# Encoder layer: retention and gated mixing, cross-attention, and Strassen-type gated FFN

A Trainium2 kernel in Tile, and a series of changes to it. Each change is traced through the code, then its result is given.

The kernel normalises and projects 12 row tiles of 128, mixes them by retention heads and a gating unit, applies cross-attention over a memory, and ends with a gated FFN in seven block products per matrix pair. Most fp32 operands are split into a high and a low `F32R` part, and `mm3` multiplies them in three TensorE passes into PSUM. SBUF is cut by hand into large one-slot tiles whose 1024-column units go round in `Ring` objects, while PSUM has four `mm` and four `sm` banks. Side work sits in Python generators in `side`; each `advance()` writes the next segment of every generator into the program. The framework derives the waits from the program order of accesses, and a new tile of a tag gets the slot only when every access to the old tile is done.

## The inputs

The reference program's inputs, by name, type and shape:

~~~text
x_prompt: float32 [1, 512, 1024]
x_sample: float32 [1, 1024, 1024]
mem_prompt: float32 [1, 256, 1024]
mem_sample: float32 [1, 256, 1024]
norm_w: float32 [1, 7, 1024]
w_in: float32 [1, 1024, 3072]
ret_log_gamma: float32 [1, 2, 4]
ret_gn_w: float32 [1, 512]
sgu_norm_w: float32 [1, 512]
sgu_w: float32 [1, 4, 128, 128]
sgu_b: float32 [1, 4, 128]
w_out: float32 [1, 1024, 1024]
xa_wq: float32 [1, 1024, 1024]
xa_wkv: float32 [1, 1024, 2048]
xa_wo: float32 [1, 1024, 1024]
ffn_w_gu: float32 [1, 1024, 5632]
ffn_w_down: float32 [1, 2816, 1024]
~~~

## The kernel

This version passes the check below.

~~~python
import math
from collections import deque
from contextlib import ExitStack
import numpy as np
import concourse.bass as bass
from concourse import mybir
from concourse.masks import make_identity
from concourse._compat import with_exitstack
F32 = mybir.dt.float32
F32R = mybir.dt.float32r
AF = mybir.ActivationFunctionType
ALU = mybir.AluOpType
AX = mybir.AxisListType
P = 128
D = 1024
KT = D // P
NT = 12
SEQS = ((0, 4), (4, 8))
NF = 22
EPS = 1e-6
NP = 11
HALF = 3 * P
PRE_MIX, POST_MIX, PRE_XA, POST_XA, MEM, PRE_FFN, POST_FFN = range(7)
S_RET = 128.0 ** -0.5
S_XA = 256.0 ** -0.5
C_COS, C_SIN, C_P1, C_P2, C_COL = 0, 512, 1536, 1664, 1792
C_W = 1796
S_GN, S_SB, S_NW, S_W = 0, 4, 8, 8 + 7 * KT
class Part:
    def __init__(self, tiles):
        self.tiles = tiles
        self.units = [t[:, i * D : (i + 1) * D] for t in tiles for i in range(3)]
        self.free_ = deque(self.units)
    def alloc(self):
        u = self.free_.popleft()
        u_owner[id(u)] = (self, u)
        return u
u_owner = {}
def free(*units):
    for u in units:
        u_owner.pop(id(u))[0].free_.append(u)
class Ring:
    def __init__(self, slots):
        self.slots = slots
        self.i = -1
    def next(self):
        self.i = (self.i + 1) % len(self.slots)
        return self.slots[self.i]
def carve(units, *specs):
    room = [[u, 0] for u in units]
    out = []
    for w, n in specs:
        slots = []
        for _ in range(n):
            r = next(r for r in room if r[1] + w <= D)
            slots.append(r[0][:, r[1] : r[1] + w])
            r[1] += w
        out.append(Ring(slots))
    return out
@with_exitstack
def encoder_kernel(ctx: ExitStack, tc, x, xTp, xTs, mem, memT, norm_w, w_in, lg, small, sgu_nw, sgu_wT,
                   w_out, wq, wk, wv, wo, wgu, wd, cst, out_p, out_s):
    nc = tc.nc
    V, A, G, T = nc.vector, nc.scalar, nc.gpsimd, nc.tensor
    cpool = ctx.enter_context(tc.tile_pool(name="cpool", bufs=1))
    psp = ctx.enter_context(tc.tile_pool(name="psp", bufs=4, space=bass.MemoryType.PSUM))
    dram = ctx.enter_context(tc.tile_pool(name="dram", bufs=1, space=bass.MemoryType.DRAM))
    n_tag = [0]
    def big(tag, dtype):
        n_tag[0] += 1
        return cpool.tile([P, 3 * D], dtype, tag=tag, name=f"{tag}_{n_tag[0]}")
    RA, RB, RC, RX = (Part([big(f"{n}{i}", F32R) for i in range(3)]) for n in ("ra", "rb", "rc", "rx"))
    FA, FB, FC, FD, FE = (Part([big(n, F32)]) for n in ("fa", "fb", "fc", "fd", "fe"))
    def const(shape, name):
        return cpool.tile(shape, F32, tag=name, name=name)
    def mm():
        return psp.tile([P, 512], F32, tag="mm", name="mm")
    def sm():
        return psp.tile([P, 512], F32, tag="sm", name="sm")
    mixT = [dram.tile([P, KT, P], F32, tag=f"mixT{t}", name=f"mixT{t}") for t in range(NT)]
    oT = [dram.tile([P, KT, P], F32, tag=f"oT{b}", name=f"oT{b}") for b in range(NT)]
    x1d = [dram.tile([P, D], F32, tag=f"x1d{t}", name=f"x1d{t}") for t in range(NT)]
    x2d = [dram.tile([P, D], F32, tag=f"x2d{t}", name=f"x2d{t}") for t in range(NT)]
    kTd = [dram.tile([P, 512], F32, tag=f"kTd{t}", name=f"kTd{t}") for t in range(KT)]
    rsd = dram.tile([4, P], F32, tag="rsd", name="rsd")
    vd = [dram.tile([P, D], F32, tag=f"vd{t}", name=f"vd{t}") for t in range(4)]
    ident = const([P, P], "ident")
    make_identity(nc, ident)
    sml = const([P, S_W], "sml")
    lgt = const([P, 8], "lgt")
    neg_half = const([P, NT], "neg_half")
    V.memset(neg_half, -0.5)
    rs_x = const([P, NT], "rs_x")
    rs_xa = const([P, NT], "rs_xa")
    raw = Ring(list(FA.units))
    def nw(n, k):
        return sml[:, S_NW + n * KT + k : S_NW + n * KT + k + 1]
    def f32(ap):
        return ap.bitcast(F32)
    def split(src, hi, lo):
        A.activation(hi, src, AF.Copy)
        V.tensor_tensor(lo, src, f32(hi), op=ALU.subtract)
    def split_scaled(src, sc, hi, lo):
        A.activation(hi, src, AF.Identity, scale=sc)
        V.scalar_tensor_tensor(lo, src, sc, f32(hi), op0=ALU.mult, op1=ALU.subtract)
    def pair(*parts):
        got = []
        for p in parts * 2:
            while p.free_ and len(got) < 2:
                got.append(p.alloc())
        return tuple(got)
    def load_split(src, to):
        r = raw.next()
        nc.sync.dma_start(r, src)
        split(r, *to)
        return tuple(to)
    def mm3(ps, a, b, first, last):
        T.matmul(ps, lhsT=a[0], rhs=b[0], start=first, stop=False)
        T.matmul(ps, lhsT=a[0], rhs=b[1], start=False, stop=False)
        T.matmul(ps, lhsT=a[1], rhs=b[0], start=False, stop=last)
    uid = [0]
    def tiny(w, tag, bufs=4):
        uid[0] += 1
        return cpool.tile([P, w], F32, tag=tag, name=f"{tag}_{uid[0]}", bufs=bufs)
    def rsqrt(out, ms):
        w = out.shape[-1]
        t = tiny(w, f"rq{w}")
        V.tensor_scalar_add(t, ms, EPS)
        G.tensor_tensor(out, t, neg_half[:, :w], op=ALU.pow)
    def rms_of(sums, out):
        t = tiny(1, "rm1")
        V.tensor_scalar(t, sums[:, 0:1], sums[:, 1:2], 1.0 / D, op0=ALU.add, op1=ALU.mult)
        rsqrt(out, t)
    side = []
    def advance():
        for g in list(side):
            if next(g, side) is side:
                side.remove(g)
    def drain():
        while side:
            advance()
    def half(units, k):
        s = slice((k % 2) * 512, (k % 2) * 512 + 512)
        hi, lo = units[k // 2]
        return hi[:, s], lo[:, s]
    def ksl(pair, k):
        s = slice(k * P, (k + 1) * P)
        return pair[0][:, s], pair[1][:, s]
    cB, cC, sinT = FB.units
    cosT = cB[:, 0:512]
    DT = [cB[:, 512 + h * P : 640 + h * P] for h in range(4)]
    swT = cC[:, 0:512]
    snB = cC[:, 512:1024]
    u_units = FC.units + FD.units
    u_t = [u_units[t // 2][:, (t % 2) * 512 : (t % 2) * 512 + 512] for t in range(NT)]
    wk_units = FE.units
    xp, xu, W = [], [], []
    def xTk(k, t):
        if t < 4:
            p, o = xp[k // 2], (k % 2) * 512 + t * P
        else:
            p, o = xu[k], (t - 4) * P
        return p[0][:, o : o + P], p[1][:, o : o + P]
    def load_pairs(src, n):
        out = []
        for i in range(4):
            r = raw.next()
            nc.sync.dma_start(r, src[i])
            hi, lo = pair(RA)
            for j in range(2):
                s = slice(j * 512, (j + 1) * 512)
                split_scaled(r[:, s], nw(n, 2 * i + j), hi[:, s], lo[:, s])
            out.append((hi, lo))
            yield out
    def z_half(ps, t, a):
        for k in range(4 * a, 4 * a + 4):
            mm3(ps, xTk(k, t), half(W, k), k == 0, k == KT - 1)
    nc.sync.dma_start(sml, small)
    steady = raw.slots
    raw.slots = steady + wk_units + u_units
    first = [mm() for _ in range(4)]
    for i in range(4):
        rx, rw = raw.next(), raw.next()
        ux, uw = pair(RA), pair(RX, RC)
        xp.append(ux)
        W.append(uw)
        for j in range(2) if i == 0 else (None,):
            s = slice(0, D) if j is None else slice(j * 512, (j + 1) * 512)
            nc.sync.dma_start(rx[:, s], xTp[i][:, s])
            nc.sync.dma_start(rw[:, s], w_in[0, i][:, s])
        for j in range(2):
            s, k = slice(j * 512, (j + 1) * 512), 2 * i + j
            split_scaled(rx[:, s], nw(PRE_MIX, k), ux[0][:, s], ux[1][:, s])
            split(rw[:, s], uw[0][:, s], uw[1][:, s])
            for t in range(4):
                mm3(first[t], xTk(k, t), half(W, k), k == 0, k == KT - 1)
    ss_x = const([P, NT], "ss_x")
    def x_stats(t0, t1):
        for t in range(t0, t1):
            r = raw.next()
            nc.sync.dma_start(r, x[t])
            A.activation(r, r, AF.Square, accum_out=ss_x[:, t : t + 1])
        s = slice(t0, t1)
        V.tensor_scalar_mul(ss_x[:, s], ss_x[:, s], 1.0 / D)
        rsqrt(rs_x[:, s], ss_x[:, s])
    def u_out(t, ps):
        A.activation(u_t[t], ps, AF.Gelu_apprx_tanh, scale=rs_x[:, t : t + 1])
    x_stats(0, 4)
    raw.slots, raw.i = steady + wk_units, -1
    for t in range(4):
        u_out(t, first[t])
    first = [mm() for _ in range(4)]
    for k in range(KT):
        r = raw.next()
        nc.sync.dma_start(r, xTs[k])
        hi, lo = pair(RB, RC)
        split_scaled(r, nw(PRE_MIX, k), hi, lo)
        xu.append((hi, lo))
        for i in range(4):
            mm3(first[i], xTk(k, 4 + i), half(W, k), k == 0, k == KT - 1)
    x_stats(4, 8)
    for i in range(4):
        u_out(4 + i, first[i])
    x_stats(8, NT)
    raw.slots, raw.i = steady, -1
    nc.sync.dma_start(swT, sgu_wT)
    nc.sync.dma_start(snB, sgu_nw.partition_broadcast(P))
    nc.sync.dma_start(cosT, cst[:, C_COS : C_COS + 512])
    nc.sync.dma_start(sinT, cst[:, C_SIN : C_SIN + 1024])
    nc.sync.dma_start(lgt, lg.partition_broadcast(P))
    colc = const([P, 4], "colc")
    nc.sync.dma_start(colc, cst[:, C_COL : C_COL + 4])
    ss_m = const([P, 4], "ss_m")
    rs_m = const([P, 4], "rs_m")
    def mem_stats():
        for t in range(4):
            r = raw.next()
            nc.sync.dma_start(r, mem[t])
            A.activation(r, r, AF.Square, accum_out=ss_m[:, t : t + 1])
            yield
        V.tensor_scalar_mul(ss_m, ss_m, 1.0 / D)
        rsqrt(rs_m, ss_m)
        nc.sync.dma_start(rsd.rearrange("t p -> p t"), rs_m)
    side.append(mem_stats())
    def chunk_tiles(c, tiles, post):
        if tiles[0] in (0, 8) and c < 5:
            chunk_tiles.pre = [load_split(w_in[c + 1, i], pair(RX, RC, RA)) for i in range(2)]
        for i, t in enumerate(tiles):
            ps = mm()
            z_half(ps, t, 0)
            if t == NT - 1:
                for p in W[0:2]:
                    free(*p)
                if c < 5:
                    chunk_tiles.pre += [load_split(w_in[c + 1, j], pair(RX, RC, RA)) for j in (2, 3)]
            advance()
            z_half(ps, t, 1)
            if t == NT - 1:
                for p in W[2:4]:
                    free(*p)
                W.clear()
                W.extend(chunk_tiles.pre if c < 5 else [])
            g = post(i, t, ps)
            next(g, None)
            advance()
            side.append(g)
    vs_r, so_r = carve(wk_units, (512, 3), (512, 3))
    def post_u(i, t, ps):
        u_out(t, ps)
        yield
    def post_vs(i, t, ps):
        vg = vs_r.next()
        A.activation(vg, ps, AF.Gelu_apprx_tanh, scale=rs_x[:, t : t + 1])
        st = tiny(6, "bn6")
        V.bn_stats(st, vg)
        mv = tiny(2, "bn2")
        V.bn_aggr(mv, st)
        rs = tiny(1, "rs1")
        rsqrt(rs, mv[:, 1:2])
        V.tensor_scalar(vg, vg, mv[:, 0:1], rs, op0=ALU.subtract, op1=ALU.mult)
        G.tensor_tensor(vg, vg, snB, op=ALU.mult)
        yield
        yield
        sp = sm()
        for g in range(4):
            s = slice(g * P, (g + 1) * P)
            T.matmul(sp[:, s], lhsT=swT[:, s], rhs=vg[:, s], start=True, stop=True)
        so = u_t[t]
        for g in range(4):
            s = slice(g * P, (g + 1) * P)
            V.scalar_tensor_tensor(so[:, s], sp[:, s], sml[:, S_SB + g : S_SB + g + 1], so[:, s],
                                   op0=ALU.add, op1=ALU.mult)
        yield
        pt = sm()
        for g in range(4):
            s = slice(g * P, (g + 1) * P)
            T.transpose(pt[:, s], so[:, s], ident)
        m = so_r.next()
        A.activation(m, pt, AF.Copy)
        nc.sync.dma_start(mixT[t][:, 4:8, :], m.rearrange("p (k t) -> p k t", t=P))
    chunk_tiles(0, range(8, NT), post_u)
    chunk_tiles(1, range(NT), post_vs)
    drain()
    pk_units = FC.units + FD.units
    pks = carve(pk_units, (512, 12))[0].slots
    wk_units = FE.units + [cC]
    z_r, t1_r, t2_r, k_r, kf_r, st_r, rf_r, rb_r, m_r = carve(
        wk_units, (384, 3), (256, 3), (256, 2), (P, 2), (2 * P, 2), (P, 2), (P, 1), (P, 2), (P, 2))
    dec = const([P, 6, 4], "dec")
    pp = wk_units[3][:, 0 : 2 * P]
    nc.sync.dma_start(pp, cst[:, C_P1 : C_P1 + 2 * P])
    for h in range(4):
        lf, lb = lgt[:, h : h + 1], lgt[:, 4 + h : 5 + h]
        V.tensor_scalar_mul(DT[h], pp[:, 0:P], lf)
        V.scalar_tensor_tensor(DT[h], pp[:, P : 2 * P], lb, DT[h], op0=ALU.mult, op1=ALU.add)
        A.activation(DT[h], DT[h], AF.Exp)
        V.tensor_scalar_mul(DT[h], DT[h], S_RET)
        for i, l in enumerate((lf, lf, lb, lb)):
            A.activation(dec[:, i, h : h + 1], colc[:, i : i + 1], AF.Exp, scale=l)
    A.activation(dec[:, 4, :], lgt[:, 0:4], AF.Exp, scale=float(P))
    A.activation(dec[:, 5, :], lgt[:, 4:8], AF.Exp, scale=float(P))
    V.tensor_scalar_mul(dec[:, 1:3, :], dec[:, 1:3, :], S_RET)
    def ret_tile(h, c, n, t, ps, pk, rf):
        ef, kfs, kbs, eb, gf, gb = (dec[:, i, h : h + 1] for i in range(6))
        yp, qT, wb, sg = pk
        z = z_r.next()
        V.tensor_scalar_mul(z, ps[:, 0:384], rs_x[:, t : t + 1])
        A.activation(sg, ps[:, 384:512], AF.Silu, scale=rs_x[:, t : t + 1])
        t1, t2 = t1_r.next(), t2_r.next()
        zq = z[:, 0:256].rearrange("p (a s f) -> p s a f", a=2, s=2)
        t2q = t2.rearrange("p (a s f) -> p s a f", a=2, s=2)
        for s in range(2):
            o = c * P + s * 64
            G.tensor_tensor(t2q[:, s], zq[:, 1 - s],
                            sinT[:, o : o + 64].unsqueeze(1).broadcast_to([P, 2, 64]), op=ALU.mult)
        V.tensor_tensor(t1.rearrange("p (a f) -> p a f", f=64),
                        z[:, 0:256].rearrange("p (a f) -> p a f", f=64),
                        cosT[:, c * 64 : c * 64 + 64].unsqueeze(1).broadcast_to([P, 4, 64]), op=ALU.mult)
        V.tensor_tensor(t1, t1, t2, op=ALU.add)
        q, k, v = t1[:, 0:P], t1[:, P : 2 * P], z[:, 256:384]
        yield
        pa = sm()
        T.transpose(pa[:, 0:P], q, ident)
        T.transpose(pa[:, P : 2 * P], k, ident)
        A.activation(qT, pa[:, 0:P], AF.Copy)
        kT = k_r.next()
        A.activation(kT, pa[:, P : 2 * P], AF.Copy)
        kfb = kf_r.next()
        V.tensor_scalar_mul(kfb[:, 0:P], k, kfs)
        V.tensor_scalar_mul(kfb[:, P : 2 * P], k, kbs)
        yield
        T.matmul(pa[:, 256:384], lhsT=kT, rhs=qT, start=True, stop=True)
        sT = st_r.next()
        V.tensor_tensor(sT, pa[:, 256:384], DT[h], op=ALU.mult)
        pb = sm()
        if c > 0:
            T.matmul(pb[:, 256:384], lhsT=qT, rhs=rf, start=True, stop=True)
            T.matmul(pb[:, P : 2 * P], lhsT=kfb[:, P : 2 * P], rhs=v, start=True, stop=True)
            A.activation(wb, pb[:, P : 2 * P], AF.Copy)
        if c < n - 1:
            T.matmul(pb[:, 0:P], lhsT=kfb[:, 0:P], rhs=v, start=True, stop=True)
            if c == 0:
                V.tensor_copy(rf, pb[:, 0:P])
            else:
                V.scalar_tensor_tensor(rf, rf, gf, pb[:, 0:P], op0=ALU.mult, op1=ALU.add)
        yield
        T.matmul(pa[:, 384:512], lhsT=sT, rhs=v, start=True, stop=True)
        A.activation(yp, pa[:, 384:512], AF.Copy)
        if c > 0:
            V.scalar_tensor_tensor(yp, pb[:, 256:384], ef, yp, op0=ALU.mult, op1=ALU.add)
    def ret_back(h, t0, packs, tail):
        yield from tail
        yield
        n = len(packs)
        eb, gb = dec[:, 3, h : h + 1], dec[:, 5, h : h + 1]
        pend = deque()
        def finish():
            t, y = pend.popleft()
            pt = sm()
            T.transpose(pt[:, :P], y, ident)
            m = m_r.next()
            A.activation(m, pt[:, :P], AF.Identity, scale=sml[:, S_GN + h : S_GN + h + 1])
            nc.sync.dma_start(mixT[t][:, h, :], m)
        rb = None
        for c in range(n - 1, -1, -1):
            yp, qT, wb, sg = packs[c]
            if rb is not None:
                pb = sm()
                T.matmul(pb[:, 0:P], lhsT=qT, rhs=rb, start=True, stop=True)
                V.scalar_tensor_tensor(yp, pb[:, 0:P], eb, yp, op0=ALU.mult, op1=ALU.add)
            if c > 0:
                if rb is None:
                    rb = rb_r.next()
                    V.tensor_copy(rb, wb)
                else:
                    V.scalar_tensor_tensor(rb, rb, gb, wb, op0=ALU.mult, op1=ALU.add)
            st = tiny(6, "bn6")
            V.bn_stats(st, yp)
            mv = tiny(2, "bn2")
            V.bn_aggr(mv, st)
            rs = tiny(1, "rs1")
            rsqrt(rs, mv[:, 1:2])
            V.tensor_scalar(yp, yp, mv[:, 0:1], rs, op0=ALU.subtract, op1=ALU.mult)
            V.tensor_tensor(yp, yp, sg, op=ALU.mult)
            pend.append((t0 + c, yp))
            yield
            if len(pend) > 1:
                finish()
        yield
        while pend:
            finish()
    mT = []
    for h in range(4):
        for t0, n in SEQS:
            packs = []
            rf = rf_r.next()
            def post(c, t, ps):
                pk = pks[c if n == 4 else 4 + c if h % 2 == 0 else 11 - c]
                pk = tuple(pk[:, i * P : (i + 1) * P] for i in range(4))
                packs.append(pk)
                g = ret_tile(h, c, n, t, ps, pk, rf)
                return ret_back(h, t0, packs, g) if c == n - 1 else g
            chunk_tiles(2 + h, range(t0, t0 + n), post)
            if h == 3 and t0 == 0:
                for p in xp:
                    free(*p)
                for mT in load_pairs(memT, MEM):
                    pass
    for p in xu:
        free(*p)
    rsrow = sinT[:, 0:512]
    kv_r = Ring([sinT[:, 512:1024], cosT])
    nc.sync.dma_start(rsrow, rsd.rearrange("t p -> (t p)").partition_broadcast(P))
    wvs = [[load_split(wv[0, i], pair(RB)) for i in range(4)]]
    for c in range(2):
        w = wvs[c]
        if c == 0:
            wvs.append([load_split(wv[1, i], pair(RC)) for i in range(4)])
        for t in range(4):
            ps = mm()
            for k in range(KT):
                a = half(mT, k)
                mm3(ps, [q[:, t * P : (t + 1) * P] for q in a], half(w, k), k == 0, k == KT - 1)
                if k % 4 == 3:
                    advance()
            st = kv_r.next()
            A.activation(st, ps, AF.Identity, scale=rs_m[:, t : t + 1])
            nc.sync.dma_start(vd[t][:, c * 512 : c * 512 + 512], st)
        for p in w:
            free(*p)
    w_o = []
    nxt = load_split(wk[0], pair(RB))
    for d in range(KT):
        w = nxt
        if d + 1 < KT:
            nxt = load_split(wk[d + 1], pair(RB))
        w_o.append(load_split(w_out[d], (RX if d < 4 else RC).units[2 * (d % 4) : 2 * (d % 4) + 2]))
        ps = mm()
        for k in range(KT):
            mm3(ps, ksl(w, k), half(mT, k), k == 0, k == KT - 1)
            if k % 4 == 3:
                advance()
        free(*w)
        st = kv_r.next()
        V.tensor_tensor(st, ps, rsrow, op=ALU.mult)
        nc.sync.dma_start(kTd[d], st)
    drain()
    for p in mT:
        free(*p)
    BLOCKS = ((0, 1, 2, 3), (11, 10, 9, 8), (7, 6, 5, 4))
    PAIRS = ((0, 3), (1, 11), (2, 10), (9, 6), (8, 5), (7, 4))
    nb, *yu = FB.units
    y_r, = carve(yu, (512, 4))
    hT = [None] * 3
    def transposed(tiles, n, out, part):
        for kk in range(KT // 2):
            hi, lo = part.units[2 * kk : 2 * kk + 2]
            for j in range(2):
                k = 2 * kk + j
                pt = sm()
                for i, tl in enumerate(tiles):
                    T.transpose(pt[:, i * P : (i + 1) * P], tl[:, k * P : (k + 1) * P], ident)
                s = slice(j * 512, (j + 1) * 512)
                split_scaled(pt, nw(n, k), hi[:, s], lo[:, s])
            out.append((hi, lo))
            yield
    def project(src, w, n_post, res, dst, groups, a_r, xt_r, stat, use, ahead):
        nc.sync.dma_start(nb, norm_w[n_post].partition_broadcast(P))
        order = [t for b in groups for t in b]
        def fetch(t):
            return load_split(src[t].rearrange("p k t -> p (k t)"), a_r.next())
        def post(t, pss, xt, last):
            sq = tiny(2, "sq2")
            ys = [y_r.next(), y_r.next()]
            for i in range(2):
                A.activation(ys[i], pss[i], AF.Square, accum_out=sq[:, i : i + 1])
            rs = tiny(1, "rs1")
            rms_of(sq, rs)
            for i in range(2):
                s = slice(i * 512, i * 512 + 512)
                V.scalar_tensor_tensor(ys[i], pss[i], rs, nb[:, s], op0=ALU.mult, op1=ALU.mult)
                (V if last else G).tensor_tensor(xt[:, s], xt[:, s], ys[i], op=ALU.add)
            nc.sync.dma_start(dst[t], xt)
            sq = tiny(2, "sq2")
            for i in range(2):
                A.activation(ys[i], xt[:, i * 512 : i * 512 + 512], AF.Square, accum_out=sq[:, i : i + 1])
            stat(t, xt, sq)
        nxt = fetch(order[0])
        for bi, blk in enumerate(groups):
            tiles = []
            for t in blk:
                a = nxt
                pos = order.index(t)
                if pos + 1 < NT:
                    nxt = fetch(order[pos + 1])
                pss = [mm(), mm()]
                for k in range(KT):
                    ak = ksl(a, k)
                    for x0, x1, st, sp in ((0, 0, True, False), (0, 1, False, False), (1, 0, False, True)):
                        for i in range(2):
                            T.matmul(pss[i], lhsT=ak[x0], rhs=w[k][x1][:, i * 512 : i * 512 + 512],
                                     start=st and k == 0, stop=sp and k == KT - 1)
                    if pos == NT - 1:
                        if k == 3:
                            ahead()
                    if k % 4 == 3:
                        advance()
                    if k == 3:
                        xt = xt_r.next()
                        nc.sync.dma_start(xt, res[t])
                post(t, pss, xt, t == order[-1])
                tiles.append(xt)
            g = use(bi, tiles)
            next(g)
            side.append(g)
    def stat_xa(t, xt, sq):
        rms_of(sq, rs_xa[:, t : t + 1])
    wqs = []
    def load_wq(h, d):
        wqs.append(load_split(wq[2 * h + d], RX.units[3 * d : 3 * d + 2]))
    def ahead_xa():
        load_wq(0, 0)
        load_wq(0, 1)
    def use_xa(bi, tiles):
        hT[bi] = []
        yield
        yield
        yield from transposed(tiles, PRE_XA, hT[bi], (RA, RB, RC)[bi])
    project(mixT, w_o, POST_MIX, x, x1d, BLOCKS, Ring([(RA.units[8], RB.units[8]), (RX.units[8], RC.units[8])]),
            Ring(FC.units + FD.units), stat_xa, use_xa, ahead_xa)
    e_r, = carve(FE.units[:2], (512, 4))
    o_r = Ring([FE.units[2], FD.units[0]])
    w_o = []
    khs, vhs = [], []
    def load_k(h):
        r = raw.next()
        for d in range(2):
            nc.sync.dma_start(r[:, d * 512 : d * 512 + 512], kTd[2 * h + d])
        u = RX.units[6:8]
        split(r, *u)
        khs.append(u)
    def load_v(h):
        r = raw.next()
        for t in range(4):
            nc.sync.dma_start(r[:, t * 256 : t * 256 + 256], vd[t][:, h * 256 : h * 256 + 256])
        u = RX.units[5], RX.units[8]
        split(r, *u)
        vhs.append(u)
    def q_proj(bi, d, qh, w):
        ps = mm()
        for k in range(KT):
            mm3(ps, ksl(w, k), half(hT[bi], k), k == 0, k == KT - 1)
            if k % 4 == 3:
                advance()
        s = slice(d * 512, d * 512 + 512)
        split(ps, qh[0][:, s], qh[1][:, s])
    def scores(h, bi, qh):
        sq = 0 if bi == 0 else 1
        kh = khs[h]
        es = []
        for i2 in range(2):
            ps = sm()
            for j in range(2):
                i = 2 * i2 + j
                for d in range(2):
                    a = [q[:, d * 512 + i * P : d * 512 + i * P + P] for q in qh]
                    b = [q[:, d * 512 + sq * 256 : d * 512 + sq * 256 + 256] for q in kh]
                    mm3(ps[:, j * 256 : j * 256 + 256], a, b, d == 0, d == 1)
            mx = tiny(2, "mx2")
            V.reduce_max(mx, ps.rearrange("p (j m) -> p j m", j=2), axis=AX.X)
            e = e_r.next()
            sums = tiny(2, "sm2")
            sc = tiny(2, "sc2")
            for j in range(2):
                t = BLOCKS[bi][2 * i2 + j]
                V.tensor_scalar_mul(sc[:, j : j + 1], rs_xa[:, t : t + 1], S_XA)
            nbias = tiny(2, "nb2")
            V.scalar_tensor_tensor(nbias, mx, -1.0, sc, op0=ALU.mult, op1=ALU.mult)
            for j in range(2):
                s = slice(j * 256, j * 256 + 256)
                A.activation(e[:, s], ps[:, s], AF.Exp, scale=sc[:, j : j + 1], bias=nbias[:, j : j + 1],
                             accum_out=sums[:, j : j + 1])
            V.reciprocal(sums, sums)
            for j in range(2):
                s = slice(j * 256, j * 256 + 256)
                V.tensor_scalar_mul(e[:, s], e[:, s], sums[:, j : j + 1])
            es.append(e)
        return es
    def weights_T(es):
        for m in range(2):
            pt = sm()
            for i in range(4):
                o = (i % 2) * 256 + m * P
                T.transpose(pt[:, i * P : (i + 1) * P], es[i // 2][:, o : o + P], ident)
            s = slice(m * 512, m * 512 + 512)
            split(pt, pT[0][:, s], pT[1][:, s])
    def values(h, bi):
        sq = 0 if bi == 0 else 1
        o = o_r.next().rearrange("p (t d q) -> p t d q", t=4, d=2)
        for d in range(2):
            ps = mm()
            for m in range(2):
                vo = (2 * sq + m) * 256 + d * P
                mm3(ps, [q[:, vo : vo + P] for q in vhs[h]],
                    [q[:, m * 512 : m * 512 + 512] for q in pT], m == 0, m == 1)
            A.activation(o[:, :, d, :], ps.rearrange("p (t q) -> p t q", t=4), AF.Copy)
        for i, t in enumerate(BLOCKS[bi]):
            nc.sync.dma_start(oT[t][:, 2 * h : 2 * h + 2, :], o[:, i])
    qh, pT = (RA.units[8], RB.units[8]), (RX.units[2], RC.units[8])
    load_k(0)
    load_v(0)
    before = None
    for h in range(4):
        for bi in range(3):
            last = bi == 2
            q_proj(bi, 0, qh, wqs[2 * h])
            if last and h < 3:
                load_wq(h + 1, 0)
            if before is not None:
                weights_T(before[2])
            q_proj(bi, 1, qh, wqs[2 * h + 1])
            if last and h < 3:
                load_wq(h + 1, 1)
            if before is not None:
                values(*before[:2])
            if bi == 0 and h > 0:
                load_v(h)
            if h == 3 and bi < 2:
                w_o += [load_split(wo[4 * bi + i], (RA, RB)[bi].units[2 * i : 2 * i + 2]) for i in range(4)]
            before = (h, bi, scores(h, bi, qh))
            if last and h < 3:
                load_k(h + 1)
    drain()
    def finish_xa():
        yield
        weights_T(before[2])
        yield
        values(*before[:2])
    nrow = raw.slots.pop()
    raw.i = 0
    nc.sync.dma_start(nrow, norm_w[PRE_FFN].partition_broadcast(P))
    NAMES = ("A11", "S2", "A12", "S3", "S1", "A22", "S4")
    S = {}
    sd = {n: dram.tile([P, 4, HALF], F32, tag=f"sd{n}", name=f"sd{n}") for n in NAMES}
    def take_S():
        tiles = RC.tiles + RX.tiles[1:] + [big("fd", F32R), big("fe", F32R)]
        for n, t in zip(NAMES, tiles):
            S[n] = t[:, 0 : 4 * HALF], t[:, 4 * HALF : 8 * HALF]
    def s_views(n):
        return [q.rearrange("p (k t) -> p k t", t=HALF) for q in S[n]]
    def k4(ap):
        return ap.rearrange("p (k t) -> p k t", t=P)
    def use_ffn(i, tiles):
        g, j = divmod(i, 3)
        js = slice(j * P, (j + 1) * P)
        yield
        yield
        if i == 0:
            take_S()
        ps = []
        for a in range(2):
            for b in range(2):
                pt = sm()
                for k in range(4):
                    kk = 4 * b + k
                    T.transpose(pt[:, k * P : (k + 1) * P], tiles[a][:, kk * P : (kk + 1) * P], ident)
                ps.append(pt)
            yield
        p11, p12, p21, p22 = ps
        def emit(n, src, psum=False):
            if g == 0:
                hi, lo = s_views(n)
                split(k4(src), hi[:, :, js], lo[:, :, js])
                return
            if psum:
                c = y_r.next()
                A.activation(c, src, AF.Copy)
                src = c
            nc.sync.dma_start(sd[n][:, :, js], k4(src))
        emit("A11", p11, True)
        emit("A12", p12, True)
        t21, s1 = y_r.next(), y_r.next()
        A.activation(t21, p21, AF.Copy)
        V.tensor_tensor(s1, p22, t21, op=ALU.add)
        emit("S1", s1)
        emit("A22", p22, True)
        s2 = y_r.next()
        V.tensor_tensor(s2, s1, p11, op=ALU.subtract)
        emit("S2", s2)
        V.tensor_tensor(t21, p11, t21, op=ALU.subtract)
        emit("S3", t21)
        V.tensor_tensor(s1, p12, s2, op=ALU.subtract)
        emit("S4", s1)
    def stat_ffn(t, xt, sq):
        rs = tiny(1, "rs1")
        rms_of(sq, rs)
        V.scalar_tensor_tensor(xt, xt, rs, nrow, op0=ALU.mult, op1=ALU.mult)
    TS = {}
    queue = deque()
    t_r = Ring(RA.units[0:5])
    land = [raw.slots, FB.units[0:2]]
    tmps = [FB.units[2][:, 0:512], FB.units[2][:, 512:D], None, None]
    def load_raw(q):
        p, up = divmod(q % (2 * NP), 2)
        for i in range(2):
            nc.sync.dma_start(land[q % 2][i], wgu[up * NF + 2 * p + i])
    def sums(q):
        r, r2 = land[q % 2]
        b11, b21, b12, b22 = r[:, 0:512], r[:, 512:D], r2[:, 0:512], r2[:, 512:D]
        t1, t2, t3, t4 = tmps
        G.tensor_tensor(t1, b12, b11, op=ALU.subtract)
        G.tensor_tensor(t2, b22, t1, op=ALU.subtract)
        G.tensor_tensor(t3, b22, b12, op=ALU.subtract)
        G.tensor_tensor(t4, b21, t2, op=ALU.subtract)
        queue.extend((q, i, t) for i, t in enumerate((b11, t2, b21, t3, t1, t4, b22)))
    def make_T():
        if queue:
            q, i, src = queue.popleft()
            u = t_r.next()
            split(src, u[:, 0:512], u[:, 512:D])
            TS[q, i] = u
    def ahead_ffn():
        load_raw(0)
    side.append(finish_xa())
    project(oT, w_o, POST_XA, x1d, x2d, PAIRS, Ring([(RA.units[8], RB.units[8]), RX.units[0:2]]),
            Ring(FC.units), stat_ffn, use_ffn, ahead_ffn)
    tmps[2:] = [FA.units[2][:, 0:512], FA.units[2][:, 512:D]]
    sums(0)
    for _ in range(5):
        make_T()
    drain()
    ext = FC.tiles[0]
    hidden = RB.tiles[0]
    cs_r = Ring([t[:, i * HALF : (i + 1) * HALF] for t in [big("rb1", F32)] for i in range(8)])
    acc = [u for t in (big("rb2", F32), big("rx0", F32)) for u in Part([t]).units]
    wds = RA.units[5:7], RA.units[7:9]
    tiles_of = [[PAIRS[3 * g + i][j] for j in range(2) for i in range(3)] for g in range(2)]
    def down(first, pos):
        ps = [sm(), sm()]
        for f in range(2):
            o = f * 2 * 2 * HALF + pos * P
            a = hidden[:, o : o + P], hidden[:, 2 * HALF + o : 2 * HALF + o + P]
            for i in range(2):
                mm3(ps[i], a, [q[:, i * 512 : i * 512 + 512] for q in wds[f]], f == 0, f == 1)
        for i in range(2):
            s = acc[pos][:, i * 512 : i * 512 + 512]
            if first:
                A.activation(s, ps[i], AF.Copy)
            else:
                V.tensor_tensor(s, s, ps[i], op=ALU.add)
        return ps
    def final(g, pos, x_r, last):
        t = tiles_of[g][pos]
        a = acc[pos]
        xt = x_r.next()
        nc.sync.dma_start(xt, x2d[t])
        sq = tiny(2, "sq2")
        for i in range(2):
            j = jk_r.next()
            A.activation(j, a[:, i * 512 : i * 512 + 512], AF.Square, accum_out=sq[:, i : i + 1])
        rs = tiny(1, "rs1")
        rms_of(sq, rs)
        dst = out_p[t * P : (t + 1) * P, :] if t < 4 else out_s[(t - 4) * P : (t - 3) * P, :]
        for i in range(2):
            s = slice(i * 512, i * 512 + 512)
            V.scalar_tensor_tensor(a[:, s], a[:, s], rs, frow[:, s], op0=ALU.mult, op1=ALU.mult)
            (G if i == 0 and not last else V).tensor_tensor(a[:, s], a[:, s], xt[:, s], op=ALU.add)
            nc.sync.dma_start(dst[:, s], a[:, s])
    frow = ext[:, 0:D]
    x_r = Ring([ext[:, D : 2 * D]])
    jk_r = Ring([ext[:, 2 * D : 2 * D + 512], ext[:, 2 * D + 512 : 3 * D]])
    s_land = Ring([ext[:, 0 : 4 * HALF], ext[:, 4 * HALF : 8 * HALF]])
    NG = 2 * 2 * NP
    SV = {}
    pend = None
    for q in range(NG):
        g, r = divmod(q, 2 * NP)
        p, up = divmod(r, 2)
        c = {}
        if up == 0:
            gated = c
        for step in range(7):
            u = TS.pop((q, step))
            name = NAMES[step]
            ps = mm()[:, 0:HALF]
            for k in range(4):
                b = [v[:, k * HALF : (k + 1) * HALF] for v in S[name]]
                a = u[:, k * P : (k + 1) * P], u[:, 512 + k * P : 512 + (k + 1) * P]
                mm3(ps, a, b, k == 0, k == 3)
            if step == 0:
                c[11] = cs_r.next()
                A.activation(c[11], ps, AF.Copy)
            elif step == 1:
                c[12] = cs_r.next()
                V.tensor_tensor(c[12], c[11], ps, op=ALU.add)
            elif step == 2:
                V.tensor_tensor(c[11], c[11], ps, op=ALU.add)
            elif step == 3:
                c[22] = cs_r.next()
                V.tensor_tensor(c[22], c[12], ps, op=ALU.add)
            elif step == 4:
                p5 = ps
                V.tensor_tensor(c[12], c[12], ps, op=ALU.add)
            elif step == 5:
                c[21] = cs_r.next()
                V.tensor_tensor(c[21], c[22], ps, op=ALU.add)
                V.tensor_tensor(c[22], c[22], p5, op=ALU.add)
            else:
                V.tensor_tensor(c[12], c[12], ps, op=ALU.add)
            for n in {2: (11,), 5: (21, 22), 6: (12,)}.get(step, ()):
                if up == 0:
                    A.activation(c[n], c[n], AF.Silu)
                else:
                    G.tensor_tensor(c[n], c[n], gated[n], op=ALU.mult)
            if step == 0 and q + 1 < NG:
                load_raw(q + 1)
            if step == 2 and q + 1 < NG:
                sums(q + 1)
            make_T()
            if step in (2, 4, 6) and q > 1:
                pos = step // 2 - 1 + 3 * up
                down(p == 1, pos)
            if up and step == 3:
                for i in range(2):
                    nc.sync.dma_start(land[1][i], wd[2 * p + i])
            if r == 2 * NP - 1 and g == 0:
                t = s_land.next()
                nc.sync.dma_start(t, sd[name].rearrange("p k t -> p (k t)"))
                split(t, *S[name])
            if g == 1 and p == 0 and step in (2, 4, 6):
                pos = step // 2 - 1 + 3 * up
                if pos == 0:
                    nc.sync.dma_start(frow, norm_w[POST_FFN].partition_broadcast(P))
                final(0, pos, x_r, False)
        if up:
            for i in range(2):
                split(land[1][i], *wds[i])
            for n, o in ((11, 0), (21, HALF), (12, 4 * HALF), (22, 5 * HALF)):
                split(c[n], hidden[:, o : o + HALF], hidden[:, 2 * HALF + o : 3 * HALF + o])
    more = [u for t in RC.tiles[:1] for u in Part([big("rc0", F32)]).units]
    x_r = Ring([x_r.slots[0]] + more)
    for pos in range(6):
        down(False, pos)
        final(1, pos, x_r, pos == 5)
def _tables():
    f = np.float32
    half = 64
    inv = np.power(f(10000.0), -np.arange(half, dtype=f) / f(half)).astype(f)
    ang = np.arange(1024, dtype=f)[:, None] * inv[None, :]
    cos = np.cos(ang).astype(f).reshape(8, P, half).transpose(1, 0, 2).reshape(P, 512)
    sin = np.sin(ang).astype(f).reshape(8, P, half).transpose(1, 0, 2)
    sin = np.stack([-sin, sin], axis=2).reshape(P, 1024)
    i = np.arange(P, dtype=f)
    dist = i[None, :] - i[:, None]
    cols = np.stack([i + 1, P - 1 - i, i, P - i], axis=1)
    return np.concatenate([cos, sin, np.maximum(dist, 0), np.maximum(-dist, 0), cols], axis=1).astype(f)
def _layout(inp):
    c = np.ascontiguousarray
    a = {k: np.asarray(v) for k, v in inp.items()}
    x = np.concatenate([a["x_prompt"][0], a["x_sample"][0]], axis=0)
    mem = np.concatenate([a["mem_prompt"][0], a["mem_sample"][0]], axis=0)
    xT = x.T.reshape(KT, P, NT * P)
    w = a["w_in"][0]
    heads = [np.concatenate([w[:, g * 512 + h * P : g * 512 + h * P + P] for g in range(4)], axis=1)
             for h in range(4)]
    chunks = [w[:, 2048:2560], w[:, 2560:3072]] + heads
    def kpairs(m):
        return m.reshape(KT // 2, 2, P, 512).transpose(0, 2, 1, 3).reshape(KT // 2, P, D)
    def cols(m):
        n = m.shape[1] // P
        return c(m.reshape(KT, P, n, P).transpose(2, 1, 0, 3).reshape(n, P, D))
    nwv = a["norm_w"][0]
    small = np.concatenate([
        a["ret_gn_w"][0].reshape(4, P).T,
        a["sgu_b"][0].T,
        nwv.reshape(7 * KT, P).T,
    ], axis=1)
    wkv = a["xa_wkv"][0]
    return {
        "x": c(x.reshape(NT, P, D)),
        "xTp": c(xT[:, :, :512].reshape(4, 2, P, 512).transpose(0, 2, 1, 3).reshape(4, P, D)),
        "xTs": c(xT[:, :, 512:]),
        "mem": c(mem.reshape(4, P, D)),
        "memT": c(mem.T.reshape(4, 2, P, 512).transpose(0, 2, 1, 3).reshape(4, P, D)),
        "norm_w": c(nwv),
        "w_in": c(np.stack([kpairs(m) for m in chunks])),
        "lg": c(a["ret_log_gamma"][0].reshape(8)),
        "small": c(small),
        "sgu_nw": c(a["sgu_norm_w"][0]),
        "sgu_wT": c(a["sgu_w"][0].transpose(2, 0, 1).reshape(P, 512)),
        "w_out": c(a["w_out"][0].reshape(KT, P, D)),
        "wq": cols(a["xa_wq"][0]),
        "wk": cols(wkv[:, :D]),
        "wv": c(np.stack([kpairs(wkv[:, D + i * 512 : D + i * 512 + 512]) for i in range(2)])),
        "wo": c(a["xa_wo"][0].reshape(KT, P, D)),
        "wgu": cols(a["ffn_w_gu"][0]),
        "wd": c(a["ffn_w_down"][0].reshape(NF, P, D)),
        "cst": c(_tables()),
    }
_OUTS = [((512, D), "float32"), ((1024, D), "float32")]
def kernel(**inputs):
    import concourse.bacc as _bacc
    import concourse.tile as _tile
    from concourse.bass_utils import run_bass_kernel_spmd as _run
    nc = _bacc.Bacc("TRN2", target_bir_lowering=False, num_devices=1)
    arrays, args = {}, []
    for name, a in _layout(inputs).items():
        arrays[f"in_{name}_dram"] = a
        args.append(nc.dram_tensor(f"in_{name}_dram", a.shape, mybir.dt.from_np(a.dtype), kind="ExternalInput").ap())
    for i, (shape, dtype) in enumerate(_OUTS):
        dt = mybir.dt.from_np(np.dtype(dtype))
        args.append(nc.dram_tensor(f"out_{i}_dram", shape, dt, kind="ExternalOutput").ap())
    with _tile.TileContext(nc) as tc:
        encoder_kernel(tc, *args)
    r = _run(nc, [arrays], core_ids=[0])
    got = tuple(r.results[0][f"out_{i}_dram"][None] for i in range(len(_OUTS)))
    return got
~~~

## The check

Each version is built for the chip and then run in the instruction-level simulator with its race detector on. The run must end, and the outputs must be finite and agree with the reference within bounds. A version can fail by a data race (a PSUM bank conflict among them), a semaphore race, a deadlock, NaN or inf, wrong values, a read of memory that it has not written, or a refusal by the build. The simulator fills memory that was never written with NaN and refuses most reads of bytes that still belong to an earlier tile. Tile gives a tile its slot at its first write; tiles of one tag take their slots in the order in which the code first writes them, while other ready work may be reordered; a deadlock over slots is found when the kernel is built.

## Change 1, to the kernel above

~~~diff
--- before.py
+++ after.py
@@ -521,8 +521,7 @@
                             T.matmul(pss[i], lhsT=ak[x0], rhs=w[k][x1][:, i * 512 : i * 512 + 512],
                                      start=st and k == 0, stop=sp and k == KT - 1)
                     if pos == NT - 1:
-                        if k == 3:
-                            ahead()
+                        ahead(k)
                     if k % 4 == 3:
                         advance()
                     if k == 3:
@@ -538,9 +537,10 @@
     wqs = []
     def load_wq(h, d):
         wqs.append(load_split(wq[2 * h + d], RX.units[3 * d : 3 * d + 2]))
-    def ahead_xa():
-        load_wq(0, 0)
-        load_wq(0, 1)
+    def ahead_xa(k):
+        if k == 3:
+            load_wq(0, 0)
+            load_wq(0, 1)
     def use_xa(bi, tiles):
         hT[bi] = []
         yield
@@ -675,6 +675,7 @@
         js = slice(j * P, (j + 1) * P)
         yield
         yield
+        yield
         if i == 0:
             take_S()
         ps = []
@@ -697,33 +698,34 @@
                 A.activation(c, src, AF.Copy)
                 src = c
             nc.sync.dma_start(sd[n][:, :, js], k4(src))
-        emit("A11", p11, True)
-        emit("A12", p12, True)
-        t21, s1 = y_r.next(), y_r.next()
+        t21, s1, s2 = y_r.next(), y_r.next(), y_r.next()
         A.activation(t21, p21, AF.Copy)
         V.tensor_tensor(s1, p22, t21, op=ALU.add)
         emit("S1", s1)
-        emit("A22", p22, True)
-        s2 = y_r.next()
         V.tensor_tensor(s2, s1, p11, op=ALU.subtract)
         emit("S2", s2)
         V.tensor_tensor(t21, p11, t21, op=ALU.subtract)
         emit("S3", t21)
         V.tensor_tensor(s1, p12, s2, op=ALU.subtract)
         emit("S4", s1)
+        emit("A11", p11, True)
+        emit("A12", p12, True)
+        emit("A22", p22, True)
     def stat_ffn(t, xt, sq):
         rs = tiny(1, "rs1")
         rms_of(sq, rs)
         V.scalar_tensor_tensor(xt, xt, rs, nrow, op0=ALU.mult, op1=ALU.mult)
     TS = {}
     queue = deque()
-    t_r = Ring(RA.units[0:5])
-    land = [raw.slots, FB.units[0:2]]
-    tmps = [FB.units[2][:, 0:512], FB.units[2][:, 512:D], None, None]
+    t_r = Ring(RA.units[3:8])
+    land = [raw.slots, None]
+    tmps = [yu[1][:, 512:D], None, None, nrow[:, 0:512]]
     def load_raw(q):
         p, up = divmod(q % (2 * NP), 2)
         for i in range(2):
             nc.sync.dma_start(land[q % 2][i], wgu[up * NF + 2 * p + i])
+    def sum4(q):
+        G.tensor_tensor(tmps[3], land[q % 2][0][:, 512:D], tmps[1], op=ALU.subtract)
     def sums(q):
         r, r2 = land[q % 2]
         b11, b21, b12, b22 = r[:, 0:512], r[:, 512:D], r2[:, 0:512], r2[:, 512:D]
@@ -731,7 +733,8 @@
         G.tensor_tensor(t1, b12, b11, op=ALU.subtract)
         G.tensor_tensor(t2, b22, t1, op=ALU.subtract)
         G.tensor_tensor(t3, b22, b12, op=ALU.subtract)
-        G.tensor_tensor(t4, b21, t2, op=ALU.subtract)
+        if q > 0:
+            sum4(q)
         queue.extend((q, i, t) for i, t in enumerate((b11, t2, b21, t3, t1, t4, b22)))
     def make_T():
         if queue:
@@ -739,21 +742,26 @@
             u = t_r.next()
             split(src, u[:, 0:512], u[:, 512:D])
             TS[q, i] = u
-    def ahead_ffn():
-        load_raw(0)
+    def ahead_ffn(k):
+        if k == 0:
+            load_raw(0)
+        elif k == 3:
+            t = big("ra0", F32)
+            land[1] = [t[:, 0:D], t[:, D : 2 * D]]
+            tmps[1:3] = [t[:, 2 * D : 2 * D + 512], t[:, 2 * D + 512 : 3 * D]]
+            sums(0)
+            for _ in range(5):
+                make_T()
     side.append(finish_xa())
     project(oT, w_o, POST_XA, x1d, x2d, PAIRS, Ring([(RA.units[8], RB.units[8]), RX.units[0:2]]),
             Ring(FC.units), stat_ffn, use_ffn, ahead_ffn)
-    tmps[2:] = [FA.units[2][:, 0:512], FA.units[2][:, 512:D]]
-    sums(0)
-    for _ in range(5):
-        make_T()
-    drain()
+    sum4(0)
+    tmps[0] = nrow[:, 512:D]
     ext = FC.tiles[0]
     hidden = RB.tiles[0]
     cs_r = Ring([t[:, i * HALF : (i + 1) * HALF] for t in [big("rb1", F32)] for i in range(8)])
     acc = [u for t in (big("rb2", F32), big("rx0", F32)) for u in Part([t]).units]
-    wds = RA.units[5:7], RA.units[7:9]
+    wds = []
     tiles_of = [[PAIRS[3 * g + i][j] for j in range(2) for i in range(3)] for g in range(2)]
     def down(first, pos):
         ps = [sm(), sm()]
@@ -807,6 +815,7 @@
                 b = [v[:, k * HALF : (k + 1) * HALF] for v in S[name]]
                 a = u[:, k * P : (k + 1) * P], u[:, 512 + k * P : 512 + (k + 1) * P]
                 mm3(ps, a, b, k == 0, k == 3)
+            advance()
             if step == 0:
                 c[11] = cs_r.next()
                 A.activation(c[11], ps, AF.Copy)
@@ -853,6 +862,9 @@
                     nc.sync.dma_start(frow, norm_w[POST_FFN].partition_broadcast(P))
                 final(0, pos, x_r, False)
         if up:
+            if not wds:
+                t = big("fb", F32R)
+                wds += [(t[:, 0:D], t[:, D : 2 * D]), (t[:, 2 * D : 3 * D], RA.units[8])]
             for i in range(2):
                 split(land[1][i], *wds[i])
             for n, o in ((11, 0), (21, HALF), (12, 4 * HALF), (22, 5 * HALF)):
~~~

FFN preparation moves into the last `project` tile, `use_ffn` gains a yield and a new order, and advances inside the FFN loop replace `drain()`. Two things are to be checked: whether the last `use_ffn` generator finishes with `y_r` before the new `fb` tile is first written, and whether `w_o` in the old `ra0` tile and `RA.units[3:8]` is fully read before `ahead_ffn` refills them.

`next(g)` leaves the last `use_ffn` generator at the first of five yields, so five advances finish it. The FFN loop advances once per step, and the fifth call is `step` 4 of `q` 0; all its `y_r` draws fall there. The new `fb` tile is first written by `split(land[1][i], *wds[i])` after `step` 6 of `q` 1. `nb` is read only in `post`, `t1` in `yu[1][:, 512:D]` is written and consumed inside `ahead_ffn(3)`, and `tmps[0] = nrow[:, 512:D]` precedes `sums(1)`. Every access to the old tile stands before that first write.

`w_o[0]` to `w_o[3]` fill `RA.units[0:8]`; the other four lie in `RB`. At `pos` 11 the call `ahead(k)` follows the six matmuls of the same `k`, so at `k == 3` the last reads of those units are already in the program, and the refills wait for them.

The added yield puts the transposes of `tiles[0]` in the `k == 3` advance two tiles later, just before `xt_r.next()` reuses that unit.

Verdict: it passes the check.

Result: the version passed the check.

## Change 2, on top of change 1

~~~diff
--- before.py
+++ after.py
@@ -470,7 +470,7 @@
     BLOCKS = ((0, 1, 2, 3), (11, 10, 9, 8), (7, 6, 5, 4))
     PAIRS = ((0, 3), (1, 11), (2, 10), (9, 6), (8, 5), (7, 4))
     nb, *yu = FB.units
-    y_r, = carve(yu, (512, 4))
+    y_r = Ring([yu[0][:, 0:512], yu[0][:, 512:D], yu[1][:, 0:512]])
     hT = [None] * 3
     def transposed(tiles, n, out, part):
         for kk in range(KT // 2):
@@ -761,7 +761,8 @@
     hidden = RB.tiles[0]
     cs_r = Ring([t[:, i * HALF : (i + 1) * HALF] for t in [big("rb1", F32)] for i in range(8)])
     acc = [u for t in (big("rb2", F32), big("rx0", F32)) for u in Part([t]).units]
-    wds = []
+    t = big("fb", F32R)
+    wds = (t[:, 0:D], t[:, D : 2 * D]), (t[:, 2 * D : 3 * D], RA.units[8])
     tiles_of = [[PAIRS[3 * g + i][j] for j in range(2) for i in range(3)] for g in range(2)]
     def down(first, pos):
         ps = [sm(), sm()]
@@ -862,9 +863,6 @@
                     nc.sync.dma_start(frow, norm_w[POST_FFN].partition_broadcast(P))
                 final(0, pos, x_r, False)
         if up:
-            if not wds:
-                t = big("fb", F32R)
-                wds += [(t[:, 0:D], t[:, D : 2 * D]), (t[:, 2 * D : 3 * D], RA.units[8])]
             for i in range(2):
                 split(land[1][i], *wds[i])
             for n, o in ((11, 0), (21, HALF), (12, 4 * HALF), (22, 5 * HALF)):
~~~

The ring `y_r` shrinks to three slots, and the `fb` tile behind `wds` is created before the FFN loop. Two things are to be checked: whether every access to the old `FB` tile precedes the first write of the new `fb` tile, and whether the copies in `emit` reuse the slots of `t21`, `s1` and `s2` only after their last reads.

The call `big("fb", F32R)` now stands before the loop, but a tile takes its slot at its first write. That write is still `split(land[1][i], *wds[i])`, after `step` 6 of `q` 1. The old `FB` tile is accessed as `nb`, last in the `post` of `pos` 11; as `t1` in `yu[1][:, 512:D]`, written by `sums(0)` and last read by the fifth `make_T()`, both inside `ahead_ffn(3)`; and as `y_r`. The last generator needs five advances after `next(g)`, which are steps 0 to 4 of `q` 0. From `sums(1)` on, `tmps[0]` is `nrow[:, 512:D]`. All accesses to the old tile therefore precede the first write of the new one.

With `g == 1`, `t21, s1, s2` take the three slots of the ring, and A11, A12 and A22 then take these same slots in that order. Ahead of those copies stand the S3 store of `t21`, the S4 store of `s1`, and both reads of `s2`: its S2 store and the S4 subtraction. No yield lies between, and each copy waits for the reads of its slot. The reuse is safe.

Verdict: it passes the check.

Result: the version passed the check.

## Change 3, on top of change 1

~~~diff
--- before.py
+++ after.py
@@ -470,7 +470,8 @@
     BLOCKS = ((0, 1, 2, 3), (11, 10, 9, 8), (7, 6, 5, 4))
     PAIRS = ((0, 3), (1, 11), (2, 10), (9, 6), (8, 5), (7, 4))
     nb, *yu = FB.units
-    y_r, = carve(yu, (512, 4))
+    y_r = Ring([yu[0][:, 0:512], yu[0][:, 512:D], yu[1][:, 0:512]])
+    junk = yu[1][:, 512:D]
     hT = [None] * 3
     def transposed(tiles, n, out, part):
         for kk in range(KT // 2):
@@ -488,22 +489,25 @@
         nc.sync.dma_start(nb, norm_w[n_post].partition_broadcast(P))
         order = [t for b in groups for t in b]
         def fetch(t):
-            return load_split(src[t].rearrange("p k t -> p (k t)"), a_r.next())
-        def post(t, pss, xt, last):
+            r, a = raw.next(), a_r.next()
+            nc.sync.dma_start(r, src[t].rearrange("p k t -> p (k t)"))
+            A.activation(a[0], r, AF.Copy)
+            G.tensor_tensor(a[1], r, f32(a[0]), op=ALU.subtract)
+            return a
+        def post(t, pss, xt):
             sq = tiny(2, "sq2")
-            ys = [y_r.next(), y_r.next()]
             for i in range(2):
-                A.activation(ys[i], pss[i], AF.Square, accum_out=sq[:, i : i + 1])
+                A.activation(junk, pss[i], AF.Square, accum_out=sq[:, i : i + 1])
             rs = tiny(1, "rs1")
             rms_of(sq, rs)
             for i in range(2):
                 s = slice(i * 512, i * 512 + 512)
-                V.scalar_tensor_tensor(ys[i], pss[i], rs, nb[:, s], op0=ALU.mult, op1=ALU.mult)
-                (V if last else G).tensor_tensor(xt[:, s], xt[:, s], ys[i], op=ALU.add)
+                V.scalar_tensor_tensor(pss[i], pss[i], rs, nb[:, s], op0=ALU.mult, op1=ALU.mult)
+                V.tensor_tensor(xt[:, s], xt[:, s], pss[i], op=ALU.add)
             nc.sync.dma_start(dst[t], xt)
             sq = tiny(2, "sq2")
             for i in range(2):
-                A.activation(ys[i], xt[:, i * 512 : i * 512 + 512], AF.Square, accum_out=sq[:, i : i + 1])
+                A.activation(junk, xt[:, i * 512 : i * 512 + 512], AF.Square, accum_out=sq[:, i : i + 1])
             stat(t, xt, sq)
         nxt = fetch(order[0])
         for bi, blk in enumerate(groups):
@@ -522,12 +526,12 @@
                                      start=st and k == 0, stop=sp and k == KT - 1)
                     if pos == NT - 1:
                         ahead(k)
-                    if k % 4 == 3:
+                    if k % 2:
                         advance()
                     if k == 3:
                         xt = xt_r.next()
                         nc.sync.dma_start(xt, res[t])
-                post(t, pss, xt, t == order[-1])
+                post(t, pss, xt)
                 tiles.append(xt)
             g = use(bi, tiles)
             next(g)
@@ -543,8 +547,8 @@
             load_wq(0, 1)
     def use_xa(bi, tiles):
         hT[bi] = []
-        yield
-        yield
+        for _ in range(4):
+            yield
         yield from transposed(tiles, PRE_XA, hT[bi], (RA, RB, RC)[bi])
     project(mixT, w_o, POST_MIX, x, x1d, BLOCKS, Ring([(RA.units[8], RB.units[8]), (RX.units[8], RC.units[8])]),
             Ring(FC.units + FD.units), stat_xa, use_xa, ahead_xa)
@@ -570,7 +574,7 @@
         ps = mm()
         for k in range(KT):
             mm3(ps, ksl(w, k), half(hT[bi], k), k == 0, k == KT - 1)
-            if k % 4 == 3:
+            if k % 2:
                 advance()
         s = slice(d * 512, d * 512 + 512)
         split(ps, qh[0][:, s], qh[1][:, s])
@@ -675,6 +679,9 @@
         js = slice(j * P, (j + 1) * P)
         yield
         yield
+        for t, tl in zip(PAIRS[i], tiles):
+            V.scalar_tensor_tensor(tl, tl, rs_f[:, t : t + 1], nrow, op0=ALU.mult, op1=ALU.mult)
+        yield
         yield
         if i == 0:
             take_S()
@@ -709,17 +716,17 @@
         V.tensor_tensor(s1, p12, s2, op=ALU.subtract)
         emit("S4", s1)
         emit("A11", p11, True)
+        yield
         emit("A12", p12, True)
         emit("A22", p22, True)
+    rs_f = const([P, NT], "rs_f")
     def stat_ffn(t, xt, sq):
-        rs = tiny(1, "rs1")
-        rms_of(sq, rs)
-        V.scalar_tensor_tensor(xt, xt, rs, nrow, op0=ALU.mult, op1=ALU.mult)
+        rms_of(sq, rs_f[:, t : t + 1])
     TS = {}
     queue = deque()
     t_r = Ring(RA.units[3:8])
     land = [raw.slots, None]
-    tmps = [yu[1][:, 512:D], None, None, nrow[:, 0:512]]
+    tmps = [junk, None, None, nrow[:, 0:512]]
     def load_raw(q):
         p, up = divmod(q % (2 * NP), 2)
         for i in range(2):
@@ -755,6 +762,8 @@
     side.append(finish_xa())
     project(oT, w_o, POST_XA, x1d, x2d, PAIRS, Ring([(RA.units[8], RB.units[8]), RX.units[0:2]]),
             Ring(FC.units), stat_ffn, use_ffn, ahead_ffn)
+    advance()
+    advance()
     sum4(0)
     tmps[0] = nrow[:, 512:D]
     ext = FC.tiles[0]
~~~

Post-projection work moves to PSUM and `junk`, the pre-FFN scaling moves into `use_ffn`, and advances become more frequent. Two things are to be checked: whether the last `use_ffn` generator has read `nrow` before `sum4(0)` writes its first half, and whether `make_T` has read `t1` from `junk` before the last `post` writes there.

In `use_ffn` the scaling by `nrow` stands after the second yield. After the last `post`, `next(g)` brings the last generator to its first yield. The first `advance()` behind `project` brings it to the second, and the second `advance()` runs both `V.scalar_tensor_tensor(tl, tl, ...)` lines. Only then comes `sum4(0)`, which writes `nrow[:, 0:512]`; the other half is first written by `sums(1)` at `step` 2 of `q` 0. Both halves are read before they are overwritten.

At `pos` 11 and `k == 3`, `sums(0)` writes `t1` into `junk` and queues it as entry 4. The five `make_T()` calls that follow consume entries 0 to 4, so `t1` is read there. The last `post` writes `junk` only after `k == 7`, and its write waits for those reads. `sum4(0)` uses `t2`, not `t1`.

The PSUM arithmetic in `post` is also legal: the Trainium skill, "PSUM — Partial Sum Buffer", allows a VectorE instruction one tensor input from PSUM, and each line has only `pss[i]` there.

Verdict: it passes the check.

Result: the version passed the check.

## Change 4, on top of change 2

~~~diff
--- before.py
+++ after.py
@@ -756,7 +756,6 @@
     project(oT, w_o, POST_XA, x1d, x2d, PAIRS, Ring([(RA.units[8], RB.units[8]), RX.units[0:2]]),
             Ring(FC.units), stat_ffn, use_ffn, ahead_ffn)
     sum4(0)
-    tmps[0] = nrow[:, 512:D]
     ext = FC.tiles[0]
     hidden = RB.tiles[0]
     cs_r = Ring([t[:, i * HALF : (i + 1) * HALF] for t in [big("rb1", F32)] for i in range(8)])
@@ -863,6 +862,9 @@
                     nc.sync.dma_start(frow, norm_w[POST_FFN].partition_broadcast(P))
                 final(0, pos, x_r, False)
         if up:
+            if not wds:
+                t = big("fb", F32R)
+                wds += [(t[:, 0:D], t[:, D : 2 * D]), (t[:, 2 * D : 3 * D], RA.units[8])]
             for i in range(2):
                 split(land[1][i], *wds[i])
             for n, o in ((11, 0), (21, HALF), (12, 4 * HALF), (22, 5 * HALF)):
~~~

The reassignment of `tmps[0]` to `nrow[:, 512:D]` is dropped, and a conditional creation of `wds` returns to the loop. Two things are to be checked: whether the last access to the old `FB` tile through `tmps[0]` precedes the first write of the new `fb` tile, and whether `wds`, already built before the loop, is compatible with the `if not wds` block.

`tmps[0]` now stays `yu[1][:, 512:D]`, a slice of the old `FB` tile, throughout the loop. `sums(q + 1)` writes it at `step` 2 of every `q` up to 42. The new `fb` tile is first written after `step` 6 of `q` 1, by the activation in `split(land[1][i], *wds[i])` with `i` 0. `sums(1)` and `sums(2)` stand before that line, `sums(3)` to `sums(43)` behind it.

Tag `fb` has one slot. The activation waits for it, and the old tile yields it only after `sums(3)` and its successors. `sums(3)` needs `load_raw(3)`, whose DMA overwrites `land[1][0]`, and that DMA waits because the activation has not yet read `land[1][0]`. The circle is closed. The matmuls on `S["A11"]` behind it never run, so the load of `xt` into the new `rc0` tile also waits for its single slot.

`wds` is a tuple of two pairs, so `not wds` is false and the added block never runs; this place holds. The build ends in the deadlock over `fb`.

Verdict: it deadlocks.

Result: the version deadlocked.

~~~text
DeadlockException: Deadlock detected!
Tile rc0_25_16849 (needed by I-16962, InstDMACopy from kernel.py::784) is waiting for a slot of tag 'rc0' of pool 'cpool' (bufs=1); all of that tag's slots are held by rc0_7_69.
Tile fb_24_8960 (needed by I-9259, InstActivation from kernel.py::101) is waiting for a slot of tag 'fb' of pool 'cpool' (bufs=1); all of that tag's slots are held by fb_14_76.
If the tiles on a line above must be live at the same time, raise bufs= for their tag or give some of them another tag.
  line 945, in kernel: with _tile.TileContext(nc) as tc:
~~~

## Change 5, on top of change 1

~~~diff
--- before.py
+++ after.py
@@ -470,7 +470,7 @@
     BLOCKS = ((0, 1, 2, 3), (11, 10, 9, 8), (7, 6, 5, 4))
     PAIRS = ((0, 3), (1, 11), (2, 10), (9, 6), (8, 5), (7, 4))
     nb, *yu = FB.units
-    y_r, = carve(yu, (512, 4))
+    y_r = Ring([yu[0][:, 0:512], yu[0][:, 512:D], yu[1][:, 0:512]])
     hT = [None] * 3
     def transposed(tiles, n, out, part):
         for kk in range(KT // 2):
~~~

The ring `y_r` is cut from four slots to three, without `yu[1][:, 512:D]`. Two things are to be checked: whether the copies in `emit` with `g == 1` take the slots of `t21`, `s1` and `s2` only after their last reads, and whether the two slots in `ys` stay untouched by `use_ffn` generators until `post` has read them.

With `g == 1` the line `t21, s1, s2 = y_r.next(), y_r.next(), y_r.next()` takes all three slots, and the copies for A11, A12 and A22 then take the slots of `t21`, `s1` and `s2` in turn. The last read of `t21` is its S3 store, that of `s2` is the S4 subtraction, and that of `s1` is its S4 store. All three stand before `emit("A11", p11, True)` with no yield between, and each copy waits for the reads of the slot it overwrites. The reuse comes only after the last reads.

`post` draws two successive slots, which differ modulo three. A segment of `use_ffn` runs only inside `advance()`, or in the `next(g)` after `post`, and `post` calls neither. Nothing draws from `y_r` between the writes of `ys` and their last read, so the slots stay untouched.

The dropped `yu[1][:, 512:D]` serves `t1` in `sums(0)` alone, since `tmps[0] = nrow[:, 512:D]` follows. The last generator ends at `step` 4 of `q` 0, and the new `fb` tile is first written after `step` 6 of `q` 1.

Verdict: it passes the check.

Result: the version passed the check.

## Change 6, on top of change 3

~~~diff
--- before.py
+++ after.py
@@ -574,7 +574,7 @@
         ps = mm()
         for k in range(KT):
             mm3(ps, ksl(w, k), half(hT[bi], k), k == 0, k == KT - 1)
-            if k % 2:
+            if k % 4 == 3:
                 advance()
         s = slice(d * 512, d * 512 + 512)
         split(ps, qh[0][:, s], qh[1][:, s])
@@ -678,10 +678,8 @@
         g, j = divmod(i, 3)
         js = slice(j * P, (j + 1) * P)
         yield
-        yield
         for t, tl in zip(PAIRS[i], tiles):
             V.scalar_tensor_tensor(tl, tl, rs_f[:, t : t + 1], nrow, op0=ALU.mult, op1=ALU.mult)
-        yield
         yield
         if i == 0:
             take_S()
@@ -709,10 +707,12 @@
         A.activation(t21, p21, AF.Copy)
         V.tensor_tensor(s1, p22, t21, op=ALU.add)
         emit("S1", s1)
+        yield
         V.tensor_tensor(s2, s1, p11, op=ALU.subtract)
         emit("S2", s2)
         V.tensor_tensor(t21, p11, t21, op=ALU.subtract)
         emit("S3", t21)
+        yield
         V.tensor_tensor(s1, p12, s2, op=ALU.subtract)
         emit("S4", s1)
         emit("A11", p11, True)
~~~

Advances in `q_proj` become half as frequent, and the yields in `use_ffn` are moved. Two things are to be checked: whether the generator filling `hT[2]` has all four pairs written before `q_proj` first reads them, and whether `t21`, `s1`, `s2` and the four `sm` tiles keep their contents across the new yields.

The generator for `hT[2]` is left at the first of its four leading yields. Three advances pass the others, and advances four to seven each write one pair. Each `q_proj` now advances at `k` 3 and 7. The two calls for `bi` 0 give four advances and the two for `bi` 1 give four more, so the fourth pair is written at `k` 3 of `q_proj(1, 1, ...)`. `hT[2]` is first read by the call for `bi` 2, after eight advances, with all four pairs in place.

A `use_ffn` generator now ends with its seventh advance. Four fall in the tile after its pair and three in the next, at `k` 1, 3 and 5, before the following generator is appended. `post` uses `mm` banks and `junk`, never `y_r` or `sm`, so `t21`, `s1`, `s2` and the four `sm` tiles survive the yields.

The last generator scales by `nrow` in the first `advance()` behind `project`, ahead of `sum4(0)`. It ends at `step` 4 of `q` 0, while `down` first takes `sm` banks at `q` 2.

Verdict: it passes the check.

Result: the version passed the check.
